# Transformer layer with retention, attention, gated convolution feed-forward and adaptive normalisation

A Trainium2 kernel in raw Bass, and a series of changes to it. Each change is traced through the code, then its result is given.

The kernel computes one layer for 256 tokens of width 2048, from adaptive normalisation through retention, attention and a gated feed-forward to a final adaptive normalisation. The sync queue streams weights into the four slots of `raw`; the scalar engine copies each step into `whi`, the vector engine forms the remainder in `wlo`, and the tensor engine runs three matmul passes per product. The Pool queue loads the adaptation weights, the vector engine accumulates those of the later jobs into rows of `acc`, and `sum_rows` sums the partitions into PSUM with a matmul by `ones`. In the tail, `residual` updates `xb`, `final_gains` and `x_gained` multiply by `g_fin`, and `y_out` scales by `rstd` and adds the shift from banks 0 to 3 before the sync queue stores five parts. Each engine runs its own instruction list, and hand-written semaphore waits such as `step_done`, `lo_ready` and `x2_part` order them.

## The inputs

The reference program's inputs, by name, type and shape:

~~~text
x: float32 [1, 256, 2048]
c: float32 [1, 2048]
w_ada: float32 [1, 2048, 12288]
b_ada: float32 [1, 12288]
g_mix: float32 [1, 2048]
w_in: float32 [1, 2048, 5376]
b_in: float32 [1, 5376]
sinks: float32 [1, 16]
w_out: float32 [1, 2048, 2048]
g_ffn: float32 [1, 2048]
w_up: float32 [1, 2048, 11264]
w_conv: float32 [1, 3, 5632]
b_conv: float32 [1, 5632]
w_down: float32 [1, 5632, 2048]
w_final_ada: float32 [2048, 4096]
b_final_ada: float32 [4096]
g_final: float32 [2048]
~~~

## The kernel

This version passes the check below. Parts that the changes do not touch are left out, as marked.

~~~python
from contextlib import ExitStack
import numpy as np
import concourse.bass as bass
from concourse import mybir
F32 = mybir.dt.float32
F32R = mybir.dt.float32r
ALU = mybir.AluOpType
ACT = mybir.ActivationFunctionType
P = 128
D, S, FF = 2048, 256, 5632
CHUNK = 64
KT = D // P
TT = S // P
RH, RD = 4, 256
AH, AKV, AD = 16, 2, 64
FT = FF // P
EPS = 1e-6
GW = 1024
RING = 4
COL_RQ, COL_RK, COL_RV, COL_RG, COL_AQ, COL_AK = (i * GW for i in range(6))
AKV_W = 2 * AKV * AD
AK_TILES = GW // AKV_W
FRONT = 6
FRONT_START = (0, FRONT, 2 * FRONT, 3 * FRONT + 2)
AQ_STEPS = [FRONT_START[k // 4] + (0, 1, 3, 4)[k % 4] for k in range(KT)]
RQA_STEPS = [FRONT_START[r // 2] + (2, 5)[r % 2] for r in range(KT // 2)]
AK_STEPS = (3 * FRONT, 3 * FRONT + 1, 4 * FRONT + 2, 4 * FRONT + 3)
STEP_RQB = 4 * FRONT + 4
STEP_RK, STEP_RV, STEP_RG, STEP_WO0, STEP_WO1, STEP_UP = (STEP_RQB + KT // 2 + KT * i for i in range(6))
HEAD_BANK = (5, 6, 7, 4)
UG = FF // (GW // 4)
STEP_DN = STEP_UP + UG * KT // 2
STEPS = STEP_DN + 2 * FT
LOOP = 8
Y_PARTS = ((0, 0, GW), (0, GW, D), (1, 0, GW), (1, GW, GW + 512), (1, GW + 512, D))
ADA_PAIRS = 4
JOB_SH2, JOB_SC2, JOB_GT1, JOB_GT2, JOB_FSC, JOB_FSH = 4, 6, 8, 10, 12, 14
JOBS = 16
JOB_DVE = JOB_SH2 + 1
PE_SLOTS = (7, 8)
PAIR_AT = (3, 7, 11, 15, 19, 23, 27, 31)
AQ_BANK, AK_BANK, ADA_BANK = (0, 1, 2, 4), 3, (3, 7, 3, 7, 3)
def build(nc, x, c, w_ada, b_ada, g_mix, w_in, b_in, sinks, w_out, g_ffn, w_up, w_conv, b_conv,
          w_down, w_final_ada, b_final_ada, g_final, rot, decay, masks, eye, out):
    ctx = ExitStack()
    with ctx:
        def sb(name, shape, dt=F32):
            return ctx.enter_context(nc.sbuf_tensor(name, shape, dt))
        def sem(name):
            return ctx.enter_context(nc.semaphore(name))
# ... lines 51 to 82 left out
        rows = arena[:, 3328:3328 + 4 * 256].rearrange("p (i n) -> p i n", n=256)
        qT = arena[:, 6400:8448].rearrange("p (h e s) -> p h e s", e=2, s=S)
        kT = arena[:, 8448:10496].rearrange("p (h e s) -> p h e s", e=2, s=S)
        ada_more = [arena[:, c:c + GW] for c in (0, GW, 4352, 4352 + GW, 10880)]
        xT = arena[:, 6400:10496].rearrange("p (k s) -> p k s", s=S)
        mask = arena[:, 10496:10752]
        pT = probs
        avT = arena[:, 12032:12032 + S]
        mod_tmp = arena[:, 11520:12032].rearrange("p (i s) -> p i s", s=S)
        rot_tmp = xb[:, 0, :].rearrange("p (i h s) -> p i h s", i=2, s=S)
        v_sb = xb[:, 0, :].rearrange("p (t e) -> p t e", t=TT)
        g_sb = gate[:, :].rearrange("p (t e) -> p t e", t=TT)
        xn1 = raw[:, 2:4, :]
        xn = arena[:, 0:4096].rearrange("p (t n) -> p t n", t=TT)
        actT = arena[:, 0:FT * S]
        glu_tmp = arena[:, FT * S:FT * S + 4 * S].rearrange("p (i s) -> p i s", s=S)
        glu_in = gate[:, 0:4 * S].rearrange("p (i s) -> p i s", s=S)
        g_fin = acc[:, 2:4, :].rearrange("p a n -> p (a n)")
        x_gain = arena[:, 0:D].rearrange("p (t n) -> p t n", t=TT)
        res1_tmp, res2_tmp = (a.rearrange("p i s -> p (i s)") for a in (mod_tmp, glu_tmp[:, 0:2, :]))
        ps = ctx.enter_context(nc.psum_tensor("ps", [P, 8, 512], F32))
        x_in = sem("x_in")
        rows_in = sem("rows_in")
        const_in = sem("const_in")
        late_in = sem("late_in")
        cact_in = sem("cact_in")
        x_again = sem("x_again")
        dec_in = sem("dec_in")
        gfin_in = sem("gfin_in")
        stored = sem("stored")
        raw_in = [sem(f"raw_in{i}") for i in range(RING)]
        ada_in = [sem(f"ada_in{i}") for i in range(2 * RING + 1)]
        bias_in = sem("bias_in")
        hi_ready = sem("hi_ready")
        lo_ready = sem("lo_ready")
        step_done = sem("step_done")
        acc_zero = sem("acc_zero")
# ... lines 120 to 169 left out
        var_ready = sem("var_ready")
        root_ready = sem("root_ready")
        rstd_ready = sem("rstd_ready")
        xn2_ready = sem("xn2_ready")
        xn2_ps = sem("xn2_ps")
        glu_part = sem("glu_part")
        glu_sum = sem("glu_sum")
        glu_lin = sem("glu_lin")
        glu_conv = sem("glu_conv")
        glu_silu = sem("glu_silu")
        glu_done = sem("glu_done")
        x2_part = sem("x2_part")
        x2_ssq = sem("x2_ssq")
        fsc_ps = sem("fsc_ps")
        fin_scale = sem("fin_scale")
        x_scaled = sem("x_scaled")
        fsh_ps = sem("fsh_ps")
        y_ready = sem("y_ready")
        dve_link = sem("dve_link")
        block = ctx.enter_context(nc.Block())
        def raw_slot(step):
            return step // 2 % RING
        def raw_of(step):
            return raw[:, raw_slot(step), step % 2 * GW:(step % 2 + 1) * GW]
        def raw_value(step):
            chunks = range(raw_slot(step), step // 2 + 1, RING)
            return sum(32 if STEP_UP <= 2 * chunk < STEP_DN or 2 * chunk < STEP_RQB else 16 for chunk in chunks)
        def rows_before(job):
            return KT * job - KT * JOB_DVE
        def bias_value(job):
            return 32 * (job + 1) if type(job) is int and job <= JOB_SH2 else 16 * job + 16 * (JOB_DVE + 1)
        PAIRS = KT // 2
        def ada_slot(job, k):
            return k % (2 * RING) if job < JOB_SH2 else PE_SLOTS[k % 2] if job == JOB_SH2 else k % RING
        def ada_of_slot(slot):
            return ada_raw[:, slot, :] if slot < RING else ada_more[slot - RING]
        def ada_value(job, k):
            if job < JOB_SH2:
                return 16 * (2 * job + k // 8 + 1)
            if job == JOB_SH2:
                return 16 * (2 * JOB_SH2 * (1 - k % 2) + k // 2 + 1)
            return 16 * (4 * job - 2 * JOB_DVE - 2 + k // RING + 1)
        def x_bank(b):
            return (0, 1, 2, 4, 5, 6, 0, 1)[b]
        def acc_of(job):
            return job % 4 if job < JOB_GT2 else (job - JOB_GT2) % 4
        def x_gained(n):
            t, b = (n % 4) // 2, n % 2
            cb = slice(GW + b * 512, GW + (b + 1) * 512)
            return x_gain[:, t, b * 512:(b + 1) * 512], xb[:, t, cb], g_fin[:, cb]
        def mod_parts(job):
            if job < JOB_SH2:
                return [(1, 4 * job, 4, slice(0, 8, 2)), (0, 4 * job, 4, slice(1, 8, 2))]
            if job == JOB_SH2:
                return [(3, 0, 4, slice(0, 8, 2)), (3, 4, 4, slice(1, 8, 2))]
            return [(3 if job < JOB_SC2 else 2, 8 * (job % 2), 8, slice(0, 8))]
        H_ATT, H_RET, H_UP, H_ACT = KT, KT + 4, KT + 8, 2 * KT + 8
        @block.sync
        def _(sp):
            def load(chunk, src, k=2):
                if chunk >= RING:
                    sp.wait_ge(lo_ready, 2 * (chunk - RING + 1))
                sp.dma_start(raw[:, chunk % RING, :].rearrange("p (k n) -> p k n", k=k), src)\
                    .then_inc(raw_in[chunk % RING], 16)
            xin = x[0].rearrange("(t p) n -> p t n", p=P)
            for t in range(TT):
                sp.dma_start(xb[:, t, :], xin[:, t, :]).then_inc(x_in, 16)
            sp.dma_start(ident[:, :], eye[:, :]).then_inc(rows_in, 16)
            sp.dma_start(rows[0:KT, 0, 0:P], g_mix[0].rearrange("(k p) -> k p", p=P)).then_inc(rows_in, 16)
            sp.dma_start(rows[KT:2 * KT, 0, 0:P], g_ffn[0].rearrange("(k p) -> k p", p=P)).then_inc(rows_in, 16)
# ... lines 240 to 244 left out
            sp.dma_start(rows[2 * FT:2 * FT + 10, 2, 0:P],
                         b_in[0, COL_AQ:COL_AK + AKV_W].rearrange("(k p) -> k p", p=P)).then_inc(rows_in, 16)
            sp.dma_start(rows[0:8, 3, :], b_in[0, 0:2 * GW].rearrange("(k p) -> k p", p=RD)).then_inc(rows_in, 16)
            w_in_k = w_in[0].rearrange("(k p) n -> p k n", p=P)
            def load_step(step, src, k):
                if step % 2 == 0 and step >= 2 * RING:
                    sp.wait_ge(lo_ready, step - 2 * RING + 2)
                sp.dma_start(raw_of(step).rearrange("p (k n) -> p k n", k=k), src).then_inc(raw_in[raw_slot(step)], 16)
            for step in range(STEP_RQB):
                if step < 3 * FRONT:
# ... lines 255 to 302 left out
            def down_turn(turn, k0, group, slots):
                for n, i in enumerate(slots):
                    sp.wait_ge(lo_ready, turn * LOOP + (STEP_DN - LOOP + 2 * (i + 1)))
                    slot = raw_slot(STEP_DN + 2 * i)
                    sp.dma_start(raw[:, slot, :].rearrange("p (k n) -> p k n", k=2),
                                 w_dn_k[:, bass.ds(k0 + 2 * n, 2), group * GW:(group + 1) * GW])\
                        .then_inc(raw_in[slot], 16)
            with sp.Fori(0, 5) as turn:
                down_turn(turn, turn * LOOP, 0, range(4))
            down_turn(5, 40, 0, range(2))
            down_turn(5, 0, 1, range(2, 4))
            with sp.Fori(6, 8) as turn:
                down_turn(turn, turn * LOOP - FT, 1, range(4))
            with sp.Fori(8, 10) as turn:
                down_turn(turn, turn * LOOP - FT, 1, range(4))
            sp.wait_ge(fsc_ps, 4)
            sp.dma_start(g_fin, g_final.rearrange("(a n) -> a n", a=1).broadcast_to([P, D])).then_inc(gfin_in, 16)
            down_turn(10, 10 * LOOP - FT, 1, range(4))
            yout = out[0].rearrange("(t p) n -> p t n", p=P)
            for n, (t, c0, c1) in enumerate(Y_PARTS):
                sp.wait_ge(y_ready, n + 1)
                sp.dma_start(yout[:, t, c0:c1], xb[:, t, c0:c1]).then_inc(stored, 16)
            sp.wait_ge(stored, 16 * len(Y_PARTS))
        @block.gpsimd
        def _(pool):
            ada_k = w_ada[0].rearrange("(p k) n -> p k n", k=KT)
            ada_2k = w_ada[0, :, 0:2 * D].rearrange("(p k) (s n) -> p k s n", k=KT, s=2)
            fin_k = w_final_ada.rearrange("(p k) n -> p k n", k=KT)
            def column(job):
                if job < JOB_SH2:
                    return job * 512
                part = {JOB_SH2: 3 * D, JOB_SC2: 4 * D, JOB_GT1: 2 * D, JOB_GT2: 5 * D, JOB_FSC: D, JOB_FSH: 0}
                return part[job - job % 2] + (job % 2) * GW
            def start_acc(job):
                a, col = acc[:, acc_of(job), :], column(job)
                before = [j for j in range(job) if acc_of(j) == acc_of(job)]
                if before and before[-1] < JOB_GT1:
                    pool.wait_ge(ada_red, before[-1] + 1)
                elif before:
                    pool.wait_ge(gt_ps, 2 * (before[-1] - JOB_GT1 + 1))
                nc.gpsimd.memset(a, 0.0).then_inc(acc_zero, 1)
# ... lines 344 to 348 left out
                elif job < JOB_FSC:
                    pool.dma_start(a[0:1, :], b_ada[0:1, col:col + GW]).then_inc(bias_in, 16)
                else:
                    pool.dma_start(a[0:1, :], b_final_ada[col:col + GW].rearrange("(a n) -> a n", a=1)).then_inc(bias_in, 16)
            def load_unit(job, k, slot):
                col, dst = column(job), ada_of_slot(slot).rearrange("p (a n) -> p a n", a=1)
# ... lines 355 to 357 left out
                else:
                    src = (ada_k if job < JOB_FSC else fin_k)[:, bass.ds(k, 1), col:col + GW]
                pool.dma_start(dst, src).then_inc(ada_in[slot], 16)
            def eight_units(job, turn):
                for i in range(2 * RING):
                    if i % 2 == 0 and (job or turn):
                        pool.wait_ge(ada_pe, turn * RING + (PAIRS * job - RING + i // 2 + 1))
                    load_unit(job, turn * 8 + i, i)
            def four_units(job, turn):
                for i in range(RING):
                    pool.wait_ge(ada_acc, turn * RING + (rows_before(job) - RING + i + 1))
                    load_unit(job, turn * RING + i, i)
# ... lines 370 to 389 left out
            start_acc(0)
            nc.gpsimd.memset(ones[:, :], 1.0).then_inc(ones_ready, 1)
            nc.gpsimd.memset(pick[:, :], 0.0).then_inc(ones_ready, 1)
            pool.wait_ge(ones_ready, 2)
# ... lines 394 to 396 left out
            def next_acc(job):
                pool.wait_ge(bias_in, bias_value(job))
                start_acc(job + 1)
# ... lines 400 to 422 left out
            for n in (4, 5, 6):
                pool.wait_ge(x2_part, n + 1)
                nc.gpsimd.tensor_tensor(*x_gained(n), ALU.mult).then_inc(x_scaled, 1)
        @block.scalar
        def _(act):
            def hi(step):
                act.wait_ge(raw_in[raw_slot(step)], raw_value(step))
                if step >= RING:
                    act.wait_ge(step_done, step - RING + 1)
                nc.scalar.activation(whi[:, step % RING, :], raw_of(step), ACT.Copy).then_inc(hi_ready, 1)
            def hi_turn(i, step0, steps):
                if i % 2 == 0:
                    act.wait_ge(raw_in[raw_slot(step0 + i)], steps * (4 if step0 < STEP_DN else 2) + raw_value(step0 + i))
                act.wait_ge(step_done, steps + (step0 + i - RING + 1))
                nc.scalar.activation(whi[:, i % RING, :], raw_of(step0 + i),
                                     ACT.Copy).then_inc(hi_ready, 1)
            def hi_group(step0, start=0, stop=KT):
                for step in range(step0 + start, step0 + stop):
                    hi(step)
            def modulate(k, kind, src, tmp_base, h_base):
                if k >= 2:
                    act.wait_ge(hlo_ready, h_base + k - 1)
                nc.scalar.activation(mod_tmp[:, k % 2, :], src, ACT.Identity, scale=mod_col[:, kind, k:k + 1],
                                     bias=mod_col[:, kind + 1, k:k + 1]).then_inc(tmp_ready, 1)
                act.wait_ge(tmp_ready, tmp_base + k + 1)
                nc.scalar.activation(hhi[:, k, :], mod_tmp[:, k % 2, :], ACT.Copy).then_inc(hhi_ready, 1)
            def root(n, width):
                act.wait_ge(var_ready, n)
                nc.scalar.activation(rstd[:, 0:width], rstd[:, 0:width], ACT.Sqrt).then_inc(rstd_ready, 1)
            def token_root(t, part_ready, done):
                act.wait_ge(var_ready, part_ready)
                act.wait_ge(done, 6 + 2 * t)
                nc.scalar.activation(rstd[:, t:t + 1], ssq[:, 13 + 2 * t:14 + 2 * t], ACT.Sqrt,
                                     bias=ssq[:, t:t + 1]).then_inc(root_ready, 1)
# ... lines 457 to 460 left out
            act.wait_ge(cact_ready, 1)
            nc.scalar.activation(c_pad[:, :, 0], c_act[:, :], ACT.Copy).then_inc(cact_ready, 1)
            act.wait_ge(x_in, 32)
            sink = arena[:, 6400:8448]
# ... lines 465 to 481 left out
            def queries():
                act.wait_ge(step_done, AQ_STEPS[-1] + 1)
                for i in range(8):
                    nc.scalar.activation(aqT[:, i, :], ps[:, AQ_BANK[i // 2], (i % 2) * S:(i % 2 + 1) * S],
                                         ACT.Identity, bias=conv_col2[:, 2 * FT + i:2 * FT + i + 1]).then_inc(aq_ready, 1)
# ... lines 487 to 509 left out
            def normalise(batch, part):
                act.wait_ge(den_ready, batch + 1)
                for i in range(4 * part, 4 * part + 4):
                    pt = (p0, p1)[i % 2][:, i // 2, :]
                    nc.scalar.activation(pt, pt, ACT.Copy, scale=smx[:, 5, i:i + 1]).then_inc(p_norm, 1)
            def att_tile(n):
                act.wait_ge(pt_used, 2 * n + 2)
                nc.scalar.activation(aqT[:, n, :], ps[:, 2 + (n % 2 if n >= 4 else 0), 0:S], ACT.Copy).then_inc(att_ready, 1)
            def probs_out(batch, j):
                act.wait_ge(pt_ps, 4 * batch + j + 1)
                nc.scalar.activation(pT[:, 2 * j:2 * j + 2, :], ps[:, j % 2, :].rearrange("p (h k) -> p h k", h=2),
                                     ACT.Copy).then_inc(pt_done, 1)
# ... lines 522 to 529 left out
            def mix_hi(b):
                act.wait_ge(mixt_ps, b + 1)
                nc.scalar.activation(hhi[:, 2 * b:2 * b + 2, :], ps[:, 4 + b, :].rearrange("p (k s) -> p k s", s=S),
                                     ACT.Copy).then_inc(hhi_ready, 1)
# ... lines 534 to 571 left out
            for i in range(KT):
# ... lines 573 to 583 left out
                if i == 2:
                    act.dma_start(xb[:, 0, :], x[0, 0:P, :]).then_inc(x_again, 16)
            def gate_out(n, blocks, bank0):
                for i, b in enumerate(blocks):
                    act.wait_ge(gt_ps, n + i + 1)
                    nc.scalar.activation(gate[:, b * 512:(b + 1) * 512], ps[:, bank0 + i, :], ACT.Copy).then_inc(gt_ready, 1)
            def gate_halves(n, blocks, bank):
                for i, b in enumerate(blocks):
                    for half in range(2):
                        if half == 0:
                            act.wait_ge(gt_ps, n + i + 1)
                        to, src = (slice(j * (P // 2), (j + 1) * (P // 2)) for j in (half, i))
                        nc.scalar.activation(gate[to, b * 512:(b + 1) * 512], ps[src, bank, :], ACT.Copy).then_inc(gt_ready, 1)
            def squares(n, part, done, sink):
                act.wait_ge(part, n + 1)
                t, b = (n % 4) // 2, 2 * (n // 4) + n % 2
                if n:
                    act.wait_ge(done, n)
                nc.scalar.activation(sink, xb[:, t, b * 512:(b + 1) * 512], ACT.Square, scale=D ** -0.5,
                                     accum_out=ssq[:, 8 + n:9 + n]).then_inc(done, 1)
# ... lines 604 to 626 left out
            def glu_parts(group, banks):
                for i in range(2):
                    if i == 0:
                        act.wait_ge(step_done, group * LOOP + (STEP_UP + LOOP))
                        act.wait_ge(glu_done, group * 2)
                    nc.scalar.activation(glu_in[:, 2 * i:2 * i + 2, :], banks(i)[:, :, S:2 * S], ACT.Copy).then_inc(glu_part, 1)
            def glu_linear(m, group):
                act.wait_ge(glu_sum, group * 2 + 2)
                nc.scalar.activation(glu_tmp[:, m, :], glu_in[:, m, :], ACT.Identity,
                                     scale=conv_col2[:, bass.ds(group * 2 + m, 1)],
                                     bias=conv_col2[:, bass.ds(group * 2 + (FT + m), 1)]).then_inc(glu_lin, 1)
            def glu_act(m, group):
                act.wait_ge(glu_conv, group * 4 + (2 * m + 2))
                nc.scalar.activation(glu_tmp[:, m, :], glu_tmp[:, m, :], ACT.Silu).then_inc(glu_silu, 1)
# ... lines 641 to 650 left out
            def loop_banks(q):
                return lambda i: ps[:, bass.ds(q * 4 + 2 * i, 2), :]
# ... lines 653 to 655 left out
            up_group(UG - 2, lambda i: ps[:, 2 * i:2 * i + 2, :])
            def down_turn(turn, tile0, tile_of=None, beside=None):
                for i in range(LOOP):
                    hi_turn(i, STEP_DN, turn * LOOP)
                    tile = tile0 + i if tile_of is None else tile_of(i)
                    nc.scalar.activation(hhi[:, i, :], actT[:, bass.ds(tile * S, S)], ACT.Copy).then_inc(hhi_ready, 1)
                    if beside and i % 2:
                        beside(i // 2)
# ... lines 664 to 667 left out
                glu_linear(m, UG - 1)
            for m in range(2):
                glu_act(m, UG - 1)
            down_turn(1, LOOP)
            down_turn(2, 2 * LOOP)
            gate_halves(4, (0, 1), 4)
            down_turn(3, 3 * LOOP)
            gate_halves(6, (2, 3), 5)
            down_turn(4, 4 * LOOP)
            act.wait_ge(glu_done, FT)
            down_turn(5, 0, lambda i: 40 + i if i < 4 else i - 4)
            down_turn(6, 4)
            sink = glu_tmp[:, 2:4, :].rearrange("p i s -> p (i s)")
            down_turn(7, 7 * LOOP - FT)
            down_turn(8, 8 * LOOP - FT, beside=lambda n: squares(n, x2_part, x2_ssq, sink))
            nc.scalar.activation(rstd[:, 7:8], ssq[:, 8:9], ACT.Sqrt)
            with act.Fori(9, 11) as turn:
                down_turn(turn, turn * LOOP - FT)
            for n in range(4, 8):
                squares(n, x2_part, x2_ssq, sink)
                if n % 2:
                    token_root(n // 2 - 2, n // 2 + 3, x2_ssq)
        @block.vector
        def _(dve):
            links = [0]
            def link(ins):
                links[0] += 1
                ins.then_inc(dve_link, 1)
                dve.wait_ge(dve_link, links[0])
            def lo(step):
                dve.wait_ge(hi_ready, step + 1)
                nc.vector.tensor_tensor(wlo[:, step % RING, :], raw_of(step), whi[:, step % RING, :],
                                        ALU.subtract).then_inc(lo_ready, 1)
            def lo_turn(i, step0, steps):
                dve.wait_ge(hi_ready, steps + (step0 + i + 1))
                nc.vector.tensor_tensor(wlo[:, i % RING, :], raw_of(step0 + i),
                                        whi[:, i % RING, :], ALU.subtract).then_inc(lo_ready, 1)
            def ada_row(a, w, c_col):
                nc.vector.scalar_tensor_tensor(a, w, c_col, a, ALU.mult, ALU.add).then_inc(ada_acc, 1)
            def ada(job, k):
                if k == 0:
# ... lines 709 to 713 left out
            def pe_rows(job):
                dve.wait_ge(bias_in, bias_value(job))
                dve.wait_ge(ada_pe, PAIRS * (job + 1))
                a = acc[:, acc_of(job), 0:512]
                nc.vector.tensor_tensor(a, ps[:, ADA_BANK[job], :], a, ALU.add).then_inc(ada_rows, 1)
            def ada_turn(job, buf, turn, i):
                if i == 0:
# ... lines 721 to 739 left out
            def h_lo(k, base):
                dve.wait_ge(hhi_ready, base + k + 1)
                return nc.vector.tensor_tensor(hlo[:, k, :], mod_tmp[:, k % 2, :], hhi[:, k, :],
                                               ALU.subtract).then_inc(hlo_ready, 1)
            def rstd_of(dst, src, n):
                link(nc.vector.tensor_scalar(dst, src, 1.0 / n, EPS, ALU.mult, ALU.add))
                nc.vector.reciprocal(dst, dst).then_inc(var_ready, 1)
            dve.wait_ge(ssq_ready, 2)
            rstd_of(rstd[:, 0:2], ssq[:, 0:2], D)
            dve.wait_ge(rstd_ready, 1)
            for t in range(TT):
                nc.vector.tensor_scalar(xn1[:, t, :], xb[:, t, :], rstd[:, t:t + 1], None, ALU.mult).then_inc(xn_ready, 1)
            dve.wait_ge(cact_ready, 2)
            for b in (1, 3, 5, 7):
# ... lines 754 to 757 left out
            for dst, col, count in ((g_col[:, :, :].rearrange("p i k -> p (i k)"), 0, 2 * KT), (conv_col[:, :], 32, 2 * FT),
                                    (conv_col2[:, :], 128, 2 * FT + 10),
                                    (rqk_col[:, :, :].rearrange("p e h -> p (e h)"), 256, 16)):
                nc.vector.tensor_copy(dst, ps[:, 4, col:col + count]).then_inc(cols_ready, 1)
            dve.wait_ge(cols_ready, 4)
            def unit(n):
                ada(JOB_DVE + n // KT, n % KT)
# ... lines 765 to 778 left out
            def values_out():
                dve.wait_ge(const_in, 16 * 4)
                dve.wait_ge(vt_ps, 1)
                nc.vector.tensor_copy(arena[:, 2560:2560 + 2 * P], ps[:, 2, 0:2 * P]).then_inc(av_ready, 1)
                nc.vector.tensor_copy(av[2], ps[:, 2, 2 * P:3 * P]).then_inc(av_ready, 1)
            def rotate(dst, raw_done, n, i):
                ev, od = dst[:, :, 0, :], dst[:, :, 1, :]
                cos, sin = (cs[:, j:j + 1, :].broadcast_to([P, RH, S]) for j in range(2))
# ... lines 787 to 806 left out
            def scores_out(batch, i):
                t, cols = i % 2, slice(i % 2 * P, (i % 2 + 1) * P)
                dve.wait_ge(sc_ps, 8 * (4 * batch + i // 4 + 1))
                nc.vector.tensor_tensor_reduce((p0, p1)[t][:, i // 2, :], ps[:, i // 2 % 3, cols], mask[:, cols], 1.0, -3e38,
                                               ALU.add, ALU.max, smx[:, 0, i:i + 1]).then_inc(sc_done, 1)
            def maxima(batch):
                dve.wait_ge(sc_done, 16 * batch + 16)
                sk = sink_b[:, 8 * batch:8 * batch + 8].rearrange("p (h a) -> p h a", a=1).broadcast_to([P, 8, 2])
                def pair(r):
                    return smx[:, r, :].rearrange("p (h a) -> p h a", a=2)
                link(nc.vector.scalar_tensor_tensor(pair(1), pair(0), AD ** -0.5, sk, ALU.mult, ALU.max))
                nc.vector.tensor_scalar(smx[:, 2, :], smx[:, 1, :], -1.0, None, ALU.mult).then_inc(nm_ready, 1)
                nc.vector.tensor_tensor(pair(4), sk, pair(1), ALU.subtract).then_inc(nm_ready, 1)
            def denominators(batch):
                dve.wait_ge(exp_done, 16 * batch + 16)
                dve.wait_ge(esink, batch + 1)
                link(nc.vector.tensor_tensor(smx[:, 5, :], smx[:, 3, :], smx[:, 4, :], ALU.add))
                nc.vector.reciprocal(smx[:, 5, :], smx[:, 5, :]).then_inc(den_ready, 1)
            def att_lo(i):
                dve.wait_ge(hhi_ready, H_ATT + i + 1)
                nc.vector.tensor_tensor(hlo[:, 8 + 2 * i:10 + 2 * i, :], aqT[:, 2 * i:2 * i + 2, :],
                                        hhi[:, 8 + 2 * i:10 + 2 * i, :], ALU.subtract).then_inc(hlo_ready, 1)
# ... lines 829 to 831 left out
            def units_at(p):
                return 0 if p in none_at else 2 if p in two_at else 1
# ... lines 834 to 907 left out
            def residual(n, bank0, part, gt_of, res_tmp):
                t, b = (n % 4) // 2, 2 * (n // 4) + n % 2
                dve.wait_ge(gt_ready, gt_of[b])
                link(nc.vector.tensor_tensor(res_tmp, ps[:, bank0 + n % 4, :], gate[:, b * 512:(b + 1) * 512], ALU.mult))
                xs = xb[:, t, b * 512:(b + 1) * 512]
                nc.vector.tensor_tensor(xs, xs, res_tmp, ALU.add).then_inc(part, 1)
                dve.wait_ge(part, n + 1)
# ... lines 915 to 922 left out
            def token_part(t, done):
                a, b, c = (ssq[:, 8 + n:9 + n] for n in (2 * t, 2 * t + 1, 2 * t + 4))
                part = ssq[:, t:t + 1]
                dve.wait_ge(done, 5 + 2 * t)
                link(nc.vector.tensor_tensor(part, a, b, ALU.add))
                nc.vector.scalar_tensor_tensor(part, part, EPS, c, ALU.add, ALU.add).then_inc(var_ready, 1)
            def token_rstd(t, before):
                dve.wait_ge(root_ready, before + t + 1)
                nc.vector.reciprocal(rstd[:, t:t + 1], rstd[:, t:t + 1]).then_inc(rstd_ready, 1)
            def x_norm(t, b):
                dve.wait_ge(rstd_ready, 3 + t)
                cb = slice(b * 512, (b + 1) * 512)
                nc.vector.tensor_scalar(xn[:, t, cb], xb[:, t, cb], rstd[:, t:t + 1], None, ALU.mult).then_inc(xn2_ready, 1)
            for n in (4, 5):
                dve.wait_ge(out_ps, n - 3)
                residual(n, 4, x1_part, GT1_READY, res1_tmp)
            token_part(0, x1_ssq)
            token_rstd(0, 0)
            x_norm(0, 0)
            x_norm(0, 1)
            dve.wait_ge(out_ps, 3)
            residual(6, 4, x1_part, GT1_READY, res1_tmp)
            dve.wait_ge(step_done, STEP_UP)
# ... lines 946 to 965 left out
            def glu_sums(group, banks):
                for i in range(2):
                    dve.wait_ge(glu_part, group * 2 + (i + 1))
                    part = glu_in[:, 2 * i:2 * i + 2, :]
                    nc.vector.tensor_tensor(part, banks(i)[:, :, 0:S], part, ALU.add).then_inc(glu_sum, 1)
            def taps(m, group):
                dve.wait_ge(glu_lin, group * 2 + (m + 1))
                for d in (1, 2):
                    if d == 2:
                        dve.wait_ge(glu_conv, group * 4 + (2 * m + 1))
                    nc.vector.scalar_tensor_tensor(glu_tmp[:, m, d:S], glu_in[:, m, 0:S - d],
                                                   conv_col[:, bass.ds(group * 2 + (m + (2 - d) * FT), 1)],
                                                   glu_tmp[:, m, d:S], ALU.mult, ALU.add).then_inc(glu_conv, 1)
            def glu_product(m, group):
                dve.wait_ge(glu_sum, group * 2 + 3)
                dve.wait_ge(glu_silu, group * 2 + (m + 1))
                nc.vector.tensor_tensor(actT[:, bass.ds(group * (2 * S) + m * S, S)], glu_tmp[:, m, :], glu_in[:, 2 + m, :],
                                        ALU.mult).then_inc(glu_done, 1)
            def up_group(group, banks, ada_of=None):
                for i in range(LOOP):
                    lo_turn(i, STEP_UP + LOOP, group * LOOP)
# ... lines 987 to 995 left out
            def loop_banks(q):
                return lambda i: ps[:, bass.ds(q * 4 + 2 * i, 2), :]
# ... lines 998 to 1005 left out
            up_group(UG - 2, lambda i: ps[:, 2 * i:2 * i + 2, :])
            def down_turn(turn, ada_of=None, ada_at=range(1, LOOP, 2)):
                for i in range(LOOP):
                    dve.wait_ge(hhi_ready, turn * LOOP + (H_ACT + i + 1))
                    tile = down_tile(turn, i)
                    nc.vector.tensor_tensor(hlo[:, i, :], actT[:, bass.ds(tile * S, S)], hhi[:, i, :],
                                            ALU.subtract).then_inc(hlo_ready, 1)
                    lo_turn(i, STEP_DN, turn * LOOP)
                    if ada_of is not None and i in ada_at:
                        ada_of(ada_at.index(i))
            def down_tile(turn, i):
                if type(turn) is int:
                    return (turn * LOOP + i) % FT
                return turn * LOOP + i - down_group[0] * FT
# ... lines 1020 to 1034 left out
            down_turn(7, lambda n: residual(n, 0, x2_part, GT2_READY, res2_tmp))
            down_turn(8, lambda i: ada_turn(JOB_FSH + 1, 1, 1 + i // RING, i % RING), range(LOOP))
            down_turn(9, lambda i: ada_turn(JOB_FSH + 1, 1, 3, i))
            def final_gains(part):
                if part < 2:
                    for b in (2 * part, 2 * part + 1):
                        dve.wait_ge(gfin_in, 16)
                        dve.wait_ge(fsc_ps, b + 1)
                        g = g_fin[:, b * 512:(b + 1) * 512]
                        nc.vector.scalar_tensor_tensor(g, ps[:, b, :], 1.0, g, ALU.add, ALU.mult).then_inc(fin_scale, 1)
                else:
                    t = part - 2
                    dve.wait_ge(x2_ssq, 4)
                    dve.wait_ge(fin_scale, 2)
                    nc.vector.tensor_tensor(xb[:, t, 0:GW], xb[:, t, 0:GW], g_fin[:, 0:GW], ALU.mult).then_inc(x_scaled, 1)
            down_turn(10, final_gains, (0, 1, 3, 5))
            def y_out(n):
                t, c0, c1 = Y_PARTS[n]
                dve.wait_ge(rstd_ready, 5 + t)
                dve.wait_ge(fsh_ps, 2 + 2 * (c0 // GW))
                if c0 == 0:
                    dve.wait_ge(x_scaled, 2)
                    src = xb[:, t, 0:GW]
                else:
                    dve.wait_ge(x_scaled, 4 + 2 * t)
                    src = x_gain[:, t, c0 - GW:c1 - GW]
                src, dst = (a.rearrange("p (b n) -> p b n", n=512) for a in (src, xb[:, t, c0:c1]))
                nc.vector.scalar_tensor_tensor(dst, src, rstd[:, t:t + 1], ps[:, c0 // 512:c1 // 512, :],
                                               ALU.mult, ALU.add).then_inc(y_ready, 1)
            dve.wait_ge(fin_scale, 4)
            for n in (4, 5):
                dve.wait_ge(out_ps, n)
                residual(n, 4, x2_part, GT2_READY, res2_tmp)
            token_part(0, x2_ssq)
            token_rstd(0, 2)
            y_out(0)
            y_out(1)
            dve.wait_ge(out_ps, 6)
            residual(6, 4, x2_part, GT2_READY, res2_tmp)
            dve.wait_ge(step_done, STEPS)
            residual(7, 4, x2_part, GT2_READY, res2_tmp)
            nc.vector.tensor_tensor(*x_gained(7), ALU.mult).then_inc(x_scaled, 1)
            token_part(1, x2_ssq)
            token_rstd(1, 2)
            for n in (2, 3, 4):
                y_out(n)
        @block.tensor
        def _(pe):
            def passes(out_ap, lhs, rhs, start, skip):
                nc.tensor.matmul(out_ap, lhs[0], rhs[0], start=start, stop=False, skip_group_check=skip)
                nc.tensor.matmul(out_ap, lhs[0], rhs[1], start=False, stop=False, skip_group_check=skip)
                return nc.tensor.matmul(out_ap, lhs[1], rhs[0], start=False, stop=True, skip_group_check=skip)
            def columns(slot, k, start, bank_of, cols=None, order=range(4), free=None):
                for b in order:
                    if free and free[b]:
                        pe.wait_ge(*free[b])
                    for m in (2 * b, 2 * b + 1):
                        c0 = cols(m) if cols else slice(m * P, (m + 1) * P)
                        last = passes(bank_of(b)[:, (m % 2) * S:(m % 2 + 1) * S],
                                      (whi[:, slot, c0], wlo[:, slot, c0]), (hhi[:, k, :], hlo[:, k, :]),
                                      start and m % 2 == 0, True)
                last.then_inc(step_done, 1)
            def column_pairs(slot, k0, start, bank_of):
                def tile(m, j):
                    return slice(j * 512 + m * P, j * 512 + (m + 1) * P)
# ... lines 1100 to 1108 left out
                last.then_inc(step_done, 1)
            def tokens(slot, k, start, bank0, order=range(4), free=None):
                for n in order:
                    if free and free[n]:
# ... lines 1113 to 1117 left out
                last.then_inc(step_done, 1)
            def last_tokens(step0, k0, bank0, h_base=None, between=None):
                order = [(n, i) for n in (0, 1) for i in range(3)] + [(0, 3), (1, 3)] + [(n, i) for n in (2, 3) for i in range(4)]
                for n, i in order:
                    if n == 0:
                        pe.wait_ge(lo_ready, step0 + i + 1)
                        if h_base is not None:
                            pe.wait_ge(hlo_ready, h_base + i + 1)
                    t, b, slot = n // 2, n % 2, (step0 + i) % RING
                    ts, cb = slice(t * P, (t + 1) * P), slice(b * 512, (b + 1) * 512)
                    last = passes(ps[:, bank0 + n, :], (hhi[:, k0 + i, ts], hlo[:, k0 + i, ts]),
                                  (whi[:, slot, cb], wlo[:, slot, cb]), False, True)
                    if n == 3:
                        last.then_inc(step_done, 1)
                    elif i == 3:
                        last.then_inc(out_ps, 1)
                    if (n, i) == (0, 3) and between:
                        between()
# ... lines 1136 to 1147 left out
            def sum_rows(job, bank0, done):
                pe.wait_ge(ada_acc, rows_before(job + 1))
                for b in range(2):
                    nc.tensor.matmul(ps[:, bank0 + b, :], ones[:, :], acc[:, acc_of(job), b * 512:(b + 1) * 512],
                                     start=True, stop=True).then_inc(done, 1)
            def sum_rows_halves(job, bank):
                pe.wait_ge(ada_acc, rows_before(job + 1))
# ... lines 1155 to 1193 left out
            for col, n, src in ((0, 2 * KT, rows[0:2 * KT, 0, 0:P]), (32, 2 * FT, rows[0:2 * FT, 1, 0:P]),
                                (128, 2 * FT + 10, rows[0:2 * FT + 10, 2, 0:P]), (256, 8, rows[0:8, 3, 0:RD:2]),
                                (264, 8, rows[0:8, 3, 1:RD:2])):
                nc.tensor.transpose(ps[:, 4, col:col + n], src, ident[0:n, 0:n]).then_inc(cols_ps, 1)
            def keys_values(n):
                if n == 0:
# ... lines 1200 to 1212 left out
            def split_dims(m):
                return slice((m // 2) * RD + m % 2, (m // 2 + 1) * RD, 2)
# ... lines 1215 to 1227 left out
            def att_queries(k):
                pe.wait_ge(hlo_ready, k + 1)
                pe.wait_ge(lo_ready, AQ_STEPS[k] + 1)
                columns(AQ_STEPS[k] % RING, k, k == 0, lambda b: ps[:, AQ_BANK[b], :])
# ... lines 1232 to 1234 left out
                def next_pair(n):
                    if job < 3:
                        ada_pair(job + 1, n)
# ... lines 1238 to 1404 left out
            def up_group(group, bank_of):
                pe.wait_ge(glu_sum, group * 2 + 1)
                for i in range(LOOP):
                    pe.wait_ge(lo_ready, group * LOOP + (STEP_UP + LOOP + i + 1))
                    column_pairs(i % RING, 2 * i, i == 0, bank_of)
# ... lines 1410 to 1413 left out
            def down_turn(turn, start, bank_of, stop=LOOP, first=0):
                for i in range(first, stop):
                    pe.wait_ge(hlo_ready, turn * LOOP + (H_ACT + i + 1))
                    pe.wait_ge(lo_ready, turn * LOOP + (STEP_DN + i + 1))
                    tokens(i % RING, i, start == i, bank_of(i))
# ... lines 1419 to 1424 left out
            sum_rows_halves(JOB_GT2 + 1, 5)
            with pe.Fori(3, 5) as turn:
                down_turn(turn, None, lambda i: 0)
            pe.wait_ge(gt_ready, 14)
            down_turn(5, 4, lambda i: 0 if i < 4 else 4)
            down_turn(6, None, lambda i: 4)
            down_turn(7, None, lambda i: 4)
            pe.wait_ge(x2_part, 4)
            sum_rows(JOB_FSC, 0, fsc_ps)
            down_turn(8, None, lambda i: 4)
            sum_rows(JOB_FSC + 1, 2, fsc_ps)
            down_turn(9, None, lambda i: 4)
            down_turn(10, None, lambda i: 4, LOOP - 5)
            pe.wait_ge(fin_scale, 4)
            sum_rows(JOB_FSH, 0, fsh_ps)
            down_turn(10, None, lambda i: 4, LOOP - 4, LOOP - 5)
            sum_rows(JOB_FSH + 1, 2, fsh_ps)
            last_tokens(STEPS - 4, LOOP - 4, 4, 11 * LOOP - 4 + H_ACT)
_INS = ["x", "c", "w_ada", "b_ada", "g_mix", "w_in", "b_in", "sinks", "w_out", "g_ffn", "w_up", "w_conv", "b_conv",
        "w_down", "w_final_ada", "b_final_ada", "g_final"]
def _constants():
    f32 = np.float32
    freq = f32(10000.0) ** -np.linspace(0.0, 1.0, RD // 2, dtype=f32)
    angle = (freq[:, None] * np.arange(S, dtype=f32)[None, :]).astype(np.float64)
    rot = np.stack([np.cos(angle), np.sin(angle)], axis=1).astype(f32)
    pos = np.arange(S)
    gap = np.abs(pos[None, :] - pos[:, None])
    seen = (pos[None, :] // CHUNK) >= (pos[:, None] // CHUNK)
    decay = np.zeros((P, RH, 384))
    for h in range(RH):
        d = np.where(seen, (1.0 - 2.0 ** (-5.0 - h)) ** gap, 0.0) * RD ** -0.5
        decay[:, h, 0:S] = d[0:P]
        decay[:, h, S:] = d[P:, P:]
    behind = (pos[:, None] // CHUNK) - (pos[None, :] // CHUNK)
    hidden = np.where((behind >= 0) & (behind < 2), 0.0, -1e30)
    masks = np.concatenate([hidden[0:P, 0:P], hidden[P:, :]], axis=1)
    return {"rot": rot, "decay": decay.astype(f32), "masks": masks.astype(f32), "eye": np.eye(P, dtype=f32)}
def kernel(**inputs):
# ... lines 1463 to 1467 left out
    for name, a in given.items():
        arrays[f"in_{name}"] = a
        args.append(nc.dram_tensor(f"in_{name}", a.shape, mybir.dt.from_np(a.dtype), kind="ExternalInput").ap())
    args.append(nc.dram_tensor("out_y", (1, S, D), F32, kind="ExternalOutput").ap())
# ... lines 1472 to 1475 left out
~~~

## The check

Each version is built for the chip and then run in the instruction-level simulator with its race detector on. The run must end, and the outputs must be finite and agree with the reference within bounds. A version can fail by a data race (a PSUM bank conflict among them), a semaphore race, a deadlock, NaN or inf, wrong values, a read of memory that it has not written, or a refusal by the build. The simulator fills memory that was never written with NaN and refuses most reads of bytes that still belong to an earlier tile.

## Change 1, to the kernel above

This one passes the check and is taken as given; a later change starts from it.

~~~diff
--- before.py
+++ after.py
@@ -185,6 +185,12 @@
         x_scaled = sem("x_scaled")
         fsh_ps = sem("fsh_ps")
         y_ready = sem("y_ready")
+        y_ps = sem("y_ps")
+        y_act = sem("y_act")
+        stored_act = sem("stored_act")
+        fsh_ready = sem("fsh_ready")
+        diag_ready = sem("diag_ready")
+        x_last = sem("x_last")
         dve_link = sem("dve_link")
         block = ctx.enter_context(nc.Block())
         def raw_slot(step):
~~~

## Change 2, on top of change 1

~~~diff
--- before.py
+++ after.py
@@ -98,6 +98,7 @@
         glu_tmp = arena[:, FT * S:FT * S + 4 * S].rearrange("p (i s) -> p i s", s=S)
         glu_in = gate[:, 0:4 * S].rearrange("p (i s) -> p i s", s=S)
         g_fin = acc[:, 2:4, :].rearrange("p a n -> p (a n)")
+        fsh_row, diag = acc[:, 0:2, :].rearrange("p a n -> p (a n)"), acc[:, 2, 0:P]
         x_gain = arena[:, 0:D].rearrange("p (t n) -> p t n", t=TT)
         res1_tmp, res2_tmp = (a.rearrange("p i s -> p (i s)") for a in (mod_tmp, glu_tmp[:, 0:2, :]))
         ps = ctx.enter_context(nc.psum_tensor("ps", [P, 8, 512], F32))
@@ -325,10 +326,14 @@
             sp.dma_start(g_fin, g_final.rearrange("(a n) -> a n", a=1).broadcast_to([P, D])).then_inc(gfin_in, 16)
             down_turn(10, 10 * LOOP - FT, 1, range(4))
             yout = out[0].rearrange("(t p) n -> p t n", p=P)
-            for n, (t, c0, c1) in enumerate(Y_PARTS):
-                sp.wait_ge(y_ready, n + 1)
+            for n in (0, 2, 3, 4):
+                t, c0, c1 = Y_PARTS[n]
+                if t == 0:
+                    sp.wait_ge(y_act, 2 * n + 2)
+                else:
+                    sp.wait_ge(y_ready, n - 1)
                 sp.dma_start(yout[:, t, c0:c1], xb[:, t, c0:c1]).then_inc(stored, 16)
-            sp.wait_ge(stored, 16 * len(Y_PARTS))
+            sp.wait_ge(stored, 16 * (len(Y_PARTS) - 1))
         @block.gpsimd
         def _(pool):
             ada_k = w_ada[0].rearrange("(p k) n -> p k n", k=KT)
@@ -689,10 +694,19 @@
             nc.scalar.activation(rstd[:, 7:8], ssq[:, 8:9], ACT.Sqrt)
             with act.Fori(9, 11) as turn:
                 down_turn(turn, turn * LOOP - FT)
+            for b in range(4):
+                act.wait_ge(fsh_ps, max(b + 1, 2))
+                nc.scalar.activation(fsh_row[:, b * 512:(b + 1) * 512], ps[:, b, :], ACT.Copy).then_inc(fsh_ready, 1)
             for n in range(4, 8):
                 squares(n, x2_part, x2_ssq, sink)
                 if n % 2:
                     token_root(n // 2 - 2, n // 2 + 3, x2_ssq)
+            for b in range(4):
+                act.wait_ge(y_ps, b + 1)
+                nc.scalar.activation(xb[:, 0, b * 512:(b + 1) * 512], ps[:, b, :], ACT.Copy).then_inc(y_act, 1)
+            act.wait_ge(y_act, 4)
+            act.dma_start(out[0, 0:P, GW:D], xb[:, 0, GW:D]).then_inc(stored_act, 16)
+            act.wait_ge(stored_act, 16)
         @block.vector
         def _(dve):
             links = [0]
@@ -1056,30 +1070,28 @@
             down_turn(10, final_gains, (0, 1, 3, 5))
             def y_out(n):
                 t, c0, c1 = Y_PARTS[n]
-                dve.wait_ge(rstd_ready, 5 + t)
-                dve.wait_ge(fsh_ps, 2 + 2 * (c0 // GW))
+                dve.wait_ge(rstd_ready, 6)
                 if c0 == 0:
                     dve.wait_ge(x_scaled, 2)
-                    src = xb[:, t, 0:GW]
-                else:
-                    dve.wait_ge(x_scaled, 4 + 2 * t)
-                    src = x_gain[:, t, c0 - GW:c1 - GW]
-                src, dst = (a.rearrange("p (b n) -> p b n", n=512) for a in (src, xb[:, t, c0:c1]))
-                nc.vector.scalar_tensor_tensor(dst, src, rstd[:, t:t + 1], ps[:, c0 // 512:c1 // 512, :],
-                                               ALU.mult, ALU.add).then_inc(y_ready, 1)
+                    dve.wait_ge(fsh_ready, 4)
+                    nc.vector.scalar_tensor_tensor(xb[:, t, 0:GW], xb[:, t, 0:GW], rstd[:, t:t + 1], fsh_row[:, 0:GW],
+                                                   ALU.mult, ALU.add).then_inc(y_ready, 1)
+                    return
+                dve.wait_ge(x_scaled, 5)
+                dve.wait_ge(x_last, 1)
+                nc.vector.scalar_tensor_tensor(xb[:, t, c0:c1], x_gain[:, t, c0 - GW:c1 - GW], rstd[:, t:t + 1],
+                                               fsh_row[:, c0:c1], ALU.mult, ALU.add).then_inc(y_ready, 1)
             dve.wait_ge(fin_scale, 4)
-            for n in (4, 5):
+            for n in (4, 5, 6):
                 dve.wait_ge(out_ps, n)
                 residual(n, 4, x2_part, GT2_READY, res2_tmp)
             token_part(0, x2_ssq)
             token_rstd(0, 2)
-            y_out(0)
-            y_out(1)
-            dve.wait_ge(out_ps, 6)
-            residual(6, 4, x2_part, GT2_READY, res2_tmp)
+            dve.wait_ge(rstd_ready, 5)
+            nc.vector.tensor_scalar(diag, ident[:, :], rstd[:, 0:1], None, ALU.mult).then_inc(diag_ready, 1)
             dve.wait_ge(step_done, STEPS)
             residual(7, 4, x2_part, GT2_READY, res2_tmp)
-            nc.vector.tensor_tensor(*x_gained(7), ALU.mult).then_inc(x_scaled, 1)
+            nc.vector.tensor_tensor(*x_gained(7), ALU.mult).then_inc(x_last, 1)
             token_part(1, x2_ssq)
             token_rstd(1, 2)
             for n in (2, 3, 4):
@@ -1446,6 +1458,13 @@
             down_turn(10, None, lambda i: 4, LOOP - 4, LOOP - 5)
             sum_rows(JOB_FSH + 1, 2, fsh_ps)
             last_tokens(STEPS - 4, LOOP - 4, 4, 11 * LOOP - 4 + H_ACT)
+            pe.wait_ge(diag_ready, 1)
+            pe.wait_ge(fsh_ready, 4)
+            pe.wait_ge(x_scaled, 4)
+            for b in range(4):
+                src = xb[:, 0, b * 512:(b + 1) * 512] if b < 2 else x_gain[:, 0, (b - 2) * 512:(b - 1) * 512]
+                nc.tensor.matmul(ps[:, b, :], diag, src, start=False, stop=True,
+                                 skip_group_check=True).then_inc(y_ps, 1)
 _INS = ["x", "c", "w_ada", "b_ada", "g_mix", "w_in", "b_in", "sinks", "w_out", "g_ffn", "w_up", "w_conv", "b_conv",
         "w_down", "w_final_ada", "b_final_ada", "g_final"]
 def _constants():
~~~

The change forms token tile 0's output by accumulating `diag` matmuls onto the shift sums in banks 0 to 3, and gives tile 1 its shift from `fsh_row`. Two things are to be checked: whether `fsh_row` and `diag` are written only after the last reads of the `acc` bytes they reuse, and whether each `start=False` matmul finds its shift sum in the bank, already copied out.

`acc_of(14)` is 0 and `acc_of(15)` is 1, so the last readers under `fsh_row` are the four `sum_rows` matmuls: those raising `fsh_ps` to 1 and 2 read row 0, and 3 and 4 the halves of row 1. The copies wait for 2, 2, 3 and 4. `diag` covers `g_fin[:, 0:128]`. `x_gained` reads from column `GW` up, so the last readers there are the two `final_gains` products, queued on the vector engine ahead of `diag` with the completion waits of three `residual` calls between. Both buffers have been read when they are written.

The `sum_rows` matmuls have `start=True` and fill banks 0 to 3; `last_tokens` writes banks 4 to 7. The Trainium skill's page "PSUM — Partial Sum Buffer" says a matmul without the clearing flag adds where the written bit is set, and these bits stay set. `pe.wait_ge(fsh_ready, 4)` puts all four copies ahead of the first addition.

Increments match the waits: `y_ps` 4, `y_act` 4, `y_ready` 3, `x_scaled` 5, `x_last` 1, `stored` 64, `stored_act` 16.

Verdict: it passes the check.

Result: the version passed the check.

## Change 3, on top of change 2

~~~diff
--- before.py
+++ after.py
@@ -98,7 +98,7 @@
         glu_tmp = arena[:, FT * S:FT * S + 4 * S].rearrange("p (i s) -> p i s", s=S)
         glu_in = gate[:, 0:4 * S].rearrange("p (i s) -> p i s", s=S)
         g_fin = acc[:, 2:4, :].rearrange("p a n -> p (a n)")
-        fsh_row, diag = acc[:, 0:2, :].rearrange("p a n -> p (a n)"), acc[:, 2, 0:P]
+        fsh_row, diag = acc[:, 0, :], acc[:, 2, 0:P]
         x_gain = arena[:, 0:D].rearrange("p (t n) -> p t n", t=TT)
         res1_tmp, res2_tmp = (a.rearrange("p i s -> p (i s)") for a in (mod_tmp, glu_tmp[:, 0:2, :]))
         ps = ctx.enter_context(nc.psum_tensor("ps", [P, 8, 512], F32))
@@ -188,7 +188,6 @@
         y_ready = sem("y_ready")
         y_ps = sem("y_ps")
         y_act = sem("y_act")
-        stored_act = sem("stored_act")
         fsh_ready = sem("fsh_ready")
         diag_ready = sem("diag_ready")
         x_last = sem("x_last")
@@ -326,14 +325,14 @@
             sp.dma_start(g_fin, g_final.rearrange("(a n) -> a n", a=1).broadcast_to([P, D])).then_inc(gfin_in, 16)
             down_turn(10, 10 * LOOP - FT, 1, range(4))
             yout = out[0].rearrange("(t p) n -> p t n", p=P)
-            for n in (0, 2, 3, 4):
+            for n in (0, 2, 1, 3, 4):
                 t, c0, c1 = Y_PARTS[n]
                 if t == 0:
                     sp.wait_ge(y_act, 2 * n + 2)
                 else:
                     sp.wait_ge(y_ready, n - 1)
                 sp.dma_start(yout[:, t, c0:c1], xb[:, t, c0:c1]).then_inc(stored, 16)
-            sp.wait_ge(stored, 16 * (len(Y_PARTS) - 1))
+            sp.wait_ge(stored, 16 * len(Y_PARTS))
         @block.gpsimd
         def _(pool):
             ada_k = w_ada[0].rearrange("(p k) n -> p k n", k=KT)
@@ -694,8 +693,8 @@
             nc.scalar.activation(rstd[:, 7:8], ssq[:, 8:9], ACT.Sqrt)
             with act.Fori(9, 11) as turn:
                 down_turn(turn, turn * LOOP - FT)
-            for b in range(4):
-                act.wait_ge(fsh_ps, max(b + 1, 2))
+            for b in range(2):
+                act.wait_ge(fsh_ps, b + 1)
                 nc.scalar.activation(fsh_row[:, b * 512:(b + 1) * 512], ps[:, b, :], ACT.Copy).then_inc(fsh_ready, 1)
             for n in range(4, 8):
                 squares(n, x2_part, x2_ssq, sink)
@@ -703,10 +702,7 @@
                     token_root(n // 2 - 2, n // 2 + 3, x2_ssq)
             for b in range(4):
                 act.wait_ge(y_ps, b + 1)
-                nc.scalar.activation(xb[:, 0, b * 512:(b + 1) * 512], ps[:, b, :], ACT.Copy).then_inc(y_act, 1)
-            act.wait_ge(y_act, 4)
-            act.dma_start(out[0, 0:P, GW:D], xb[:, 0, GW:D]).then_inc(stored_act, 16)
-            act.wait_ge(stored_act, 16)
+                nc.scalar.activation(xb[:, 0, b * 512:(b + 1) * 512], ps[:, b if b < 2 else b + 2, :], ACT.Copy).then_inc(y_act, 1)
         @block.vector
         def _(dve):
             links = [0]
@@ -1073,14 +1069,15 @@
                 dve.wait_ge(rstd_ready, 6)
                 if c0 == 0:
                     dve.wait_ge(x_scaled, 2)
-                    dve.wait_ge(fsh_ready, 4)
-                    nc.vector.scalar_tensor_tensor(xb[:, t, 0:GW], xb[:, t, 0:GW], rstd[:, t:t + 1], fsh_row[:, 0:GW],
+                    dve.wait_ge(fsh_ready, 2)
+                    nc.vector.scalar_tensor_tensor(xb[:, t, 0:GW], xb[:, t, 0:GW], rstd[:, t:t + 1], fsh_row,
                                                    ALU.mult, ALU.add).then_inc(y_ready, 1)
                     return
+                dve.wait_ge(fsh_ps, 4)
                 dve.wait_ge(x_scaled, 5)
                 dve.wait_ge(x_last, 1)
                 nc.vector.scalar_tensor_tensor(xb[:, t, c0:c1], x_gain[:, t, c0 - GW:c1 - GW], rstd[:, t:t + 1],
-                                               fsh_row[:, c0:c1], ALU.mult, ALU.add).then_inc(y_ready, 1)
+                                               ps[:, c0 // 512, :], ALU.mult, ALU.add).then_inc(y_ready, 1)
             dve.wait_ge(fin_scale, 4)
             for n in (4, 5, 6):
                 dve.wait_ge(out_ps, n)
@@ -1458,12 +1455,16 @@
             down_turn(10, None, lambda i: 4, LOOP - 4, LOOP - 5)
             sum_rows(JOB_FSH + 1, 2, fsh_ps)
             last_tokens(STEPS - 4, LOOP - 4, 4, 11 * LOOP - 4 + H_ACT)
+            pe.wait_ge(x2_part, 6)
+            for b in range(2):
+                nc.tensor.matmul(ps[:, 4 + b, :], ones[:, :], acc[:, acc_of(JOB_FSH + 1), b * 512:(b + 1) * 512],
+                                 start=True, stop=False, skip_group_check=True)
             pe.wait_ge(diag_ready, 1)
-            pe.wait_ge(fsh_ready, 4)
+            pe.wait_ge(fsh_ready, 2)
             pe.wait_ge(x_scaled, 4)
             for b in range(4):
                 src = xb[:, 0, b * 512:(b + 1) * 512] if b < 2 else x_gain[:, 0, (b - 2) * 512:(b - 1) * 512]
-                nc.tensor.matmul(ps[:, b, :], diag, src, start=False, stop=True,
+                nc.tensor.matmul(ps[:, b if b < 2 else b + 2, :], diag, src, start=False, stop=True,
                                  skip_group_check=True).then_inc(y_ps, 1)
 _INS = ["x", "c", "w_ada", "b_ada", "g_mix", "w_in", "b_in", "sinks", "w_out", "g_ffn", "w_up", "w_conv", "b_conv",
         "w_down", "w_final_ada", "b_final_ada", "g_final"]
~~~

The change shrinks `fsh_row` to one `acc` row, forms tile 0's upper columns in banks 4 and 5, and moves their store to the sync queue. Two things are to be checked: whether `residual` has finished reading banks 4 and 5 when the `ones` matmuls restart them, and whether `sum_rows` has read each half of `acc[:, 0, :]` before the copy behind `fsh_ps` overwrites it.

`residual` reads bank `bank0 + n % 4`, so `n` of 4 and 5 read banks 4 and 5. The reading multiply sits inside `link`, which waits for its completion before the add that increments `x2_part`. Turn 7 brings that count to 4, and these two calls bring it to 5 and 6. `pe.wait_ge(x2_part, 6)` therefore stands behind both reads, and `n` of 6 and 7 read banks 6 and 7. The `ones` matmuls restart banks 4 and 5 from row `acc_of(15)`, which is row 1 and no longer lies under `fsh_row`. Banks 2 and 3 keep tile 1's shift for `ps[:, c0 // 512, :]`.

The first `sum_rows` matmul reads `acc[:, 0, 0:512]` and raises `fsh_ps` to 1; the copy for `b` of 0 waits for 1 and writes that half. The second reads columns 512 to 1024, and the copy for `b` of 1 waits for 2. Each half is read before it is overwritten.

The stores wait for `y_act` at 2 and 4 out of 4 increments and `y_ready` at 1, 2 and 3 out of 3, and five stores give the 80 that `stored` must reach.

Verdict: it passes the check.

Result: the version passed the check.

## Change 4, on top of change 2

~~~diff
--- before.py
+++ after.py
@@ -98,7 +98,7 @@
         glu_tmp = arena[:, FT * S:FT * S + 4 * S].rearrange("p (i s) -> p i s", s=S)
         glu_in = gate[:, 0:4 * S].rearrange("p (i s) -> p i s", s=S)
         g_fin = acc[:, 2:4, :].rearrange("p a n -> p (a n)")
-        fsh_row, diag = acc[:, 0:2, :].rearrange("p a n -> p (a n)"), acc[:, 2, 0:P]
+        fsh_row, diag = acc[:, 2, :], acc[:, 3, 0:P]
         x_gain = arena[:, 0:D].rearrange("p (t n) -> p t n", t=TT)
         res1_tmp, res2_tmp = (a.rearrange("p i s -> p (i s)") for a in (mod_tmp, glu_tmp[:, 0:2, :]))
         ps = ctx.enter_context(nc.psum_tensor("ps", [P, 8, 512], F32))
@@ -188,7 +188,6 @@
         y_ready = sem("y_ready")
         y_ps = sem("y_ps")
         y_act = sem("y_act")
-        stored_act = sem("stored_act")
         fsh_ready = sem("fsh_ready")
         diag_ready = sem("diag_ready")
         x_last = sem("x_last")
@@ -326,14 +325,14 @@
             sp.dma_start(g_fin, g_final.rearrange("(a n) -> a n", a=1).broadcast_to([P, D])).then_inc(gfin_in, 16)
             down_turn(10, 10 * LOOP - FT, 1, range(4))
             yout = out[0].rearrange("(t p) n -> p t n", p=P)
-            for n in (0, 2, 3, 4):
+            for n in (0, 2, 1, 3, 4):
                 t, c0, c1 = Y_PARTS[n]
                 if t == 0:
                     sp.wait_ge(y_act, 2 * n + 2)
                 else:
                     sp.wait_ge(y_ready, n - 1)
                 sp.dma_start(yout[:, t, c0:c1], xb[:, t, c0:c1]).then_inc(stored, 16)
-            sp.wait_ge(stored, 16 * (len(Y_PARTS) - 1))
+            sp.wait_ge(stored, 16 * len(Y_PARTS))
         @block.gpsimd
         def _(pool):
             ada_k = w_ada[0].rearrange("(p k) n -> p k n", k=KT)
@@ -694,8 +693,8 @@
             nc.scalar.activation(rstd[:, 7:8], ssq[:, 8:9], ACT.Sqrt)
             with act.Fori(9, 11) as turn:
                 down_turn(turn, turn * LOOP - FT)
-            for b in range(4):
-                act.wait_ge(fsh_ps, max(b + 1, 2))
+            for b in range(2):
+                act.wait_ge(fsh_ps, b + 1)
                 nc.scalar.activation(fsh_row[:, b * 512:(b + 1) * 512], ps[:, b, :], ACT.Copy).then_inc(fsh_ready, 1)
             for n in range(4, 8):
                 squares(n, x2_part, x2_ssq, sink)
@@ -703,10 +702,7 @@
                     token_root(n // 2 - 2, n // 2 + 3, x2_ssq)
             for b in range(4):
                 act.wait_ge(y_ps, b + 1)
-                nc.scalar.activation(xb[:, 0, b * 512:(b + 1) * 512], ps[:, b, :], ACT.Copy).then_inc(y_act, 1)
-            act.wait_ge(y_act, 4)
-            act.dma_start(out[0, 0:P, GW:D], xb[:, 0, GW:D]).then_inc(stored_act, 16)
-            act.wait_ge(stored_act, 16)
+                nc.scalar.activation(xb[:, 0, b * 512:(b + 1) * 512], ps[:, b if b < 2 else b + 2, :], ACT.Copy).then_inc(y_act, 1)
         @block.vector
         def _(dve):
             links = [0]
@@ -1073,14 +1069,15 @@
                 dve.wait_ge(rstd_ready, 6)
                 if c0 == 0:
                     dve.wait_ge(x_scaled, 2)
-                    dve.wait_ge(fsh_ready, 4)
-                    nc.vector.scalar_tensor_tensor(xb[:, t, 0:GW], xb[:, t, 0:GW], rstd[:, t:t + 1], fsh_row[:, 0:GW],
+                    dve.wait_ge(fsh_ready, 2)
+                    nc.vector.scalar_tensor_tensor(xb[:, t, 0:GW], xb[:, t, 0:GW], rstd[:, t:t + 1], fsh_row,
                                                    ALU.mult, ALU.add).then_inc(y_ready, 1)
                     return
+                dve.wait_ge(fsh_ps, 4)
                 dve.wait_ge(x_scaled, 5)
                 dve.wait_ge(x_last, 1)
                 nc.vector.scalar_tensor_tensor(xb[:, t, c0:c1], x_gain[:, t, c0 - GW:c1 - GW], rstd[:, t:t + 1],
-                                               fsh_row[:, c0:c1], ALU.mult, ALU.add).then_inc(y_ready, 1)
+                                               ps[:, c0 // 512, :], ALU.mult, ALU.add).then_inc(y_ready, 1)
             dve.wait_ge(fin_scale, 4)
             for n in (4, 5, 6):
                 dve.wait_ge(out_ps, n)
@@ -1088,6 +1085,7 @@
             token_part(0, x2_ssq)
             token_rstd(0, 2)
             dve.wait_ge(rstd_ready, 5)
+            dve.wait_ge(fsc_ps, 4)
             nc.vector.tensor_scalar(diag, ident[:, :], rstd[:, 0:1], None, ALU.mult).then_inc(diag_ready, 1)
             dve.wait_ge(step_done, STEPS)
             residual(7, 4, x2_part, GT2_READY, res2_tmp)
@@ -1458,12 +1456,16 @@
             down_turn(10, None, lambda i: 4, LOOP - 4, LOOP - 5)
             sum_rows(JOB_FSH + 1, 2, fsh_ps)
             last_tokens(STEPS - 4, LOOP - 4, 4, 11 * LOOP - 4 + H_ACT)
+            pe.wait_ge(x2_part, 6)
+            for b in range(2):
+                nc.tensor.matmul(ps[:, 4 + b, :], ones[:, :], acc[:, acc_of(JOB_FSH + 1), b * 512:(b + 1) * 512],
+                                 start=True, stop=False, skip_group_check=True)
             pe.wait_ge(diag_ready, 1)
-            pe.wait_ge(fsh_ready, 4)
+            pe.wait_ge(fsh_ready, 2)
             pe.wait_ge(x_scaled, 4)
             for b in range(4):
                 src = xb[:, 0, b * 512:(b + 1) * 512] if b < 2 else x_gain[:, 0, (b - 2) * 512:(b - 1) * 512]
-                nc.tensor.matmul(ps[:, b, :], diag, src, start=False, stop=True,
+                nc.tensor.matmul(ps[:, b if b < 2 else b + 2, :], diag, src, start=False, stop=True,
                                  skip_group_check=True).then_inc(y_ps, 1)
 _INS = ["x", "c", "w_ada", "b_ada", "g_mix", "w_in", "b_in", "sinks", "w_out", "g_ffn", "w_up", "w_conv", "b_conv",
         "w_down", "w_final_ada", "b_final_ada", "g_final"]
~~~

The change places `fsh_row` in `acc[:, 2, :]` and `diag` in `acc[:, 3, 0:P]`, and forms tile 0's upper columns in banks 4 and 5. Two things are to be checked: whether `final_gains` has finished reading `g_fin[:, 0:GW]` when the scalar engine writes `fsh_row`, and whether every `x_gained` product has read the `g_fin` columns under `diag` before it is written.

`fsh_row` is `acc[:, 2, :]`, the same bytes as `g_fin[:, 0:GW]`. `down_turn(10, final_gains, (0, 1, 3, 5))` issues parts 2 and 3 after `lo_turn` with `i` of 3 and 5, and these multiply `xb[:, 0, 0:GW]` and `xb[:, 1, 0:GW]` by those columns. The first scalar copy waits for `fsh_ps` at 1. That matmul follows `pe.wait_ge(fin_scale, 4)`, which counts parts 0 and 1. Earlier on the scalar queue, the last `hi_turn` waits for `step_done` at `STEPS - 4`, a step that needs `lo_turn` up to `i` of 3.

Part 3 lies beyond both waits; its own signal is `x_scaled`, for which the copy does not wait. The scalar write and part 3's read of `acc` are a data race, and tile 1 can be multiplied by shifts in place of gains.

`diag` covers `g_fin[:, GW:GW + 128]`, which Pool's `x_gained` reads for `n` of 4 and 6. The vector engine waits for `rstd_ready` and `fsc_ps`, neither of which counts a Pool product, so this is a second race. It is met later: `diag` needs `token_root`, queued behind the copies.

Verdict: it fails with a data race.

Result: the version failed with a data race.

~~~text
RaceCondition: Single-core race (core 0)
WRITE(acc) without proper synchronization with prior op READ(acc) which is DVE instruction #1041, but this WRITE is only synchronized with DVE instructions through #1035.
Prior Instruction I-4723 : DVE TensorTensor wait:S[fin_scale]>=2 out=[dt.float32@xb_set+2048:[[4096, 128], [1, 1024]]] in=[dt.float32@xb_set+2048:[[4096, 128], [1, 1024]], dt.float32@acc_set+2048:[[4096, 128], [1, 1024]]] op=AluOpType.mult  update:S[x_scaled]++1
Current Instruction I-2780 : ACT Activation wait:S[fsh_ps]>=1 out=[dt.float32@acc_set+2048:[[4096, 128], [1, 512]]] in=[dt.float32@ps_set:[[4096, 128], [1, 512]], 0, 1, 0] func=ActivationFunctionType.Copy  update:S[fsh_ready]++1
~~~
